# A change to a kernel

A Trainium2 kernel in Tile. Each change is traced through the code before it is run; then its result is given, and at the end why.

## The inputs

From the reference program:

~~~python
D_MODEL = 1024
BATCH = 1
SEQ = 2048
DEPTH = 1
DEC_BATCH = 8
DEC_SEQ = 1
PAST_LEN = 16384
PAGE_SIZE = 128
D_MIX = D_MODEL
C_CONV = D_MIX // 2
CONV_WIDTH = 31
DN_HEADS = 4
DN_DK = (D_MIX - C_CONV) // DN_HEADS
DN_DV = DN_DK
DN_QK = DN_HEADS * DN_DK
DN_V = DN_HEADS * DN_DV
QKV_COLS = 2 * DN_QK + DN_V
SHORT_CONV = 4
DN_CHUNK = 64
N_MEM = 256
MEM_HEADS = 4
MEM_HD = D_MODEL // MEM_HEADS
D_FF = -(-8 * D_MODEL // (3 * 256)) * 256
O_GLU_A = 0
O_GLU_B = C_CONV
O_QKV = 2 * C_CONV
O_Z = O_QKV + QKV_COLS
O_BETA = O_Z + DN_V
O_DECAY = O_BETA + DN_HEADS
IN_COLS = O_DECAY + DN_HEADS
kernel_name = 'hymba_conformer_gdn_memxattn_step'
~~~

The reference program's inputs, by name, type and shape:

~~~text
x_prompt: float32 [1, 2048, 1024]
x_sample: float32 [8, 1, 1024]
mem_prompt: float32 [1, 256, 1024]
cache_conv: float32 [1, 8, 30, 512]
state_short_conv: float32 [1, 8, 3, 1536]
state_delta: float32 [1, 8, 4, 128, 128]
cache_mem_k: float32 [1, 8, 256, 4, 256]
cache_mem_v: float32 [1, 8, 256, 4, 256]
norm_mix: float32 [1, 1024]
w_in: float32 [1, 1024, 3080]
conv_w: float32 [1, 31, 512]
conv_b: float32 [1, 512]
conv_ln_g: float32 [1, 512]
conv_ln_b: float32 [1, 512]
sc_w: float32 [1, 4, 1536]
a_log: float32 [1, 4]
dt_bias: float32 [1, 4]
dn_norm: float32 [1, 128]
w_out: float32 [1, 1024, 1024]
norm_mem_q: float32 [1, 1024]
norm_mem_kv: float32 [1, 1024]
w_mq: float32 [1, 1024, 1024]
w_mk: float32 [1, 1024, 1024]
w_mv: float32 [1, 1024, 1024]
w_mo: float32 [1, 1024, 1024]
norm_ffn: float32 [1, 1024]
w_gate: float32 [1, 1024, 2816]
w_up: float32 [1, 1024, 2816]
w_down: float32 [1, 2816, 1024]
norm_f: float32 [1024]
~~~

## The kernel

This version passes the check below. Parts that the changes do not touch are left out, as marked.

~~~python
from contextlib import ExitStack
import concourse.bass as bass
import concourse.tile as tile
from concourse import mybir
from concourse.masks import make_identity
from concourse._compat import with_exitstack
F32 = mybir.dt.float32
F32R = mybir.dt.float32r
AF = mybir.ActivationFunctionType
ALU = mybir.AluOpType
AX = mybir.AxisListType
P = 128
D = 1024
KC = D // P
SEQ = 2048
TB = 512
NB = SEQ // TB
NT = TB // P
DEC = 8
CC = 512
CW = 31
H = 4
DK = 128
QKV = 1536
SC = 4
NM = 256
MH = 4
MD = 256
DFF = 2816
NF = DFF // P
O_QKV = 1024
O_Z = 2560
O_BD = 3072
HALO = 32
NW = 8
NT2 = 31
NACT = 17
RES = 5
SZ = {}
DBG = {}
TRACE = ('dn_front', 'dn_chain', 'conv_block', 'norm_dram', 'norm_x', 'attend')
NRAW = 4
class Clock:
    def __init__(self):
        self.at = {"pe": 0.0, "act": 0.0, "dve": 0.0, "pool": 0.0, "sp": 0.0, "dma": 0.0}
        self.ready, self.used = {}, {}
        self.table = None
        self.ring, self.nbank = {}, {"mm": 3, "s": 3, "o": 1, "cv": 1}
        self.lost = {}
    def when(self, aps):
        return max([self.ready.get(a.name, 0.0) for a in aps], default=0.0)
    def bank_free(self, tag):
        names, n = self.ring.get(tag, []), self.nbank[tag]
        return self.used.get(names[-n], 0.0) + 60 if len(names) >= n else 0.0
    def run(self, eng, ns, ins, out, lat=70.0):
        t = max(self.at[eng], self.when(ins), self.ready.get("free " + out.name, 0.0))
        self.at[eng] = t + ns
        for a in ins:
            self.used[a.name] = max(self.used.get(a.name, 0.0), t + ns)
        self.ready[out.name] = max(self.ready.get(out.name, 0.0), t + ns + lat)
        return t
SETS = {AF.Sigmoid: "sigmoid", AF.Silu: "silu", AF.Exp: "exp"}
def elems(ap):
    n = 1
    for x in ap.shape[1:]:
        n *= x
    return n
class Engine:
    def __init__(self, real, name, clock):
        self.real, self.name, self.clock = real, name, clock
    def __getattr__(self, op):
        f = getattr(self.real, op)
        def call(**kw):
            r = f(**kw)
            ins = [v for k, v in kw.items() if k not in ("out", "accum_out") and hasattr(v, "name") and hasattr(v, "shape")]
            out = kw["out"]
            src = kw.get("in_", kw.get("in0"))
            n = max(elems(out), elems(src)) if src is not None else elems(out)
            if self.name == "act":
                ns = 55 + 0.84 * n + 93 * (len(ins) - 1) + (110 if kw.get("accum_out") is not None else 0)
                t = SETS.get(kw.get("func"))
                if t and t != self.clock.table:
                    self.clock.table = t
                    ns += 1290
            elif self.name == "dve":
                fast = op in ("tensor_copy", "tensor_scalar") and src.space != bass.MemoryType.PSUM
                ns = 65 + n * (6.2 if op == "reciprocal" else 0.53 if fast else 1.05)
            else:
# ... lines 89 to 94 left out
class Sched:
    def __init__(self, clock):
        self.clock = clock
        self.lanes = []
        self.busy = False
        self.room = {}
        self.hook = lambda: None
    @property
    def vt(self):
        return self.clock.at["pe"]
    def add(self, gen):
        lane = [gen, self.vt, gen.__name__]
        self.lanes.append(lane)
        return lane
# ... lines 109 to 121 left out
    def tick(self):
# ... lines 123 to 125 left out
        for lane in list(self.lanes):
            while lane[0] is not None and self.due(lane[1]):
                try:
                    if lane[2] in TRACE:
                        DBG.setdefault("tr", []).append((id(lane), lane[2], lane[0].gi_frame.f_lineno if lane[0].gi_frame else 0, self.vt))
                    w = next(lane[0])
                    if isinstance(w, (int, float)):
                        w = self.vt + max(w, 1.0)
                    elif not (isinstance(w, (tuple, list)) or callable(w)):
                        w = [w]
                    lane[1] = w
                except StopIteration:
                    lane[0] = None
                    self.lanes.remove(lane)
                if isinstance(lane[1], tuple) and lane[1][0] == "dve":
                    break
        self.busy = False
    def wait(self, until, why="wait"):
        while self.vt < until:
            if not self.busy:
                self.hook()
                self.tick()
            if self.vt < until:
                d = min(100.0, until - self.vt)
                self.clock.at["pe"] += d
                self.clock.lost[why] = self.clock.lost.get(why, 0.0) + d
    def until(self, cond, why):
        t0 = self.vt
        while not cond():
            assert not self.busy
            self.hook()
            self.tick()
            if not cond():
                self.clock.at["pe"] += 50.0
                k = why + f" {int(self.vt / 1e5)}"
                self.clock.lost[k] = self.clock.lost.get(k, 0.0) + 50
                if self.vt > t0 + 2e6:
                    raise RuntimeError((why, [(l[2], l[0].gi_frame.f_lineno) for l in self.lanes], self.room["t2"](), self.room["act"]()))
    def finish(self, *lanes):
        for lane in lanes:
            self.until(lambda: lane[0] is None, "finish " + lane[2])
def chain_of(*gens):
    for g in gens:
        yield from g
def bc(ap, axis, shape):
    return ap.unsqueeze(axis).broadcast_to(shape)
@with_exitstack
def hybrid_step(ctx: ExitStack, tc: tile.TileContext, i: dict, o: list):
    nc = tc.nc
    C = Clock()
    V, A, G = Engine(nc.vector, "dve", C), Engine(nc.scalar, "act", C), Engine(nc.gpsimd, "pool", C)
    GS = nc.gpsimd
    S = Sched(C)
    def dma(out, in_, after=0.0):
        nc.sync.dma_start(out=out, in_=in_)
        n = 4
        for x in out.shape:
            n *= x
        C.at["sp"] = max(C.at["sp"] + 60, C.when([in_]), after)
        C.at["dma"] = max(C.at["dma"], C.at["sp"] + 1100) + max(n / 360.0, 60.0)
        C.ready[out.name] = max(C.ready.get(out.name, 0.0), C.at["dma"] + 900)
        C.used[in_.name] = max(C.used.get(in_.name, 0.0), C.at["dma"])
    def mm(out, lhsT, rhs, start, stop, skip=False):
        n = elems(rhs)
        four = lhsT.dtype == F32 or n < 256
        if start:
            S.wait(max(C.when([lhsT, rhs]), C.ready.get("free " + out.name, 0.0)), out.name.split("_")[0])
        else:
            S.wait(C.when([lhsT, rhs]), out.name.split("_")[0])
        nc.tensor.matmul(out, lhsT, rhs, start=start, stop=stop)
        C.run("pe", 3 + max(n, 64) * (4 if four else 1) / 2.4, [lhsT, rhs], out, 90.0)
    def transpose(out, in_, identity):
        S.wait(max(C.when([in_]), C.ready.get("free " + out.name, 0.0)), out.name.split("_")[0])
        nc.tensor.transpose(out, in_, identity)
        C.run("pe", 110.0, [in_], out, 90.0)
    cst = ctx.enter_context(tc.tile_pool(name="cst", bufs=1))
    sm = ctx.enter_context(tc.tile_pool(name="sm", bufs=2))
    wpool = ctx.enter_context(tc.tile_pool(name="wpool", bufs=NW))
    rpool = ctx.enter_context(tc.tile_pool(name="rpool", bufs=NRAW))
    t2pool = ctx.enter_context(tc.tile_pool(name="t2pool", bufs=NT2))
    cpool = ctx.enter_context(tc.tile_pool(name="cpool", bufs=2))
    apool = ctx.enter_context(tc.tile_pool(name="apool", bufs=NACT))
    psum = ctx.enter_context(tc.tile_pool(name="psum", bufs=1, space=bass.MemoryType.PSUM))
    dram = ctx.enter_context(tc.tile_pool(name="dram", bufs=1, space=bass.MemoryType.DRAM))
    W2 = 520
    uid = [0]
    def nm(s):
        uid[0] += 1
        return f"{s}_{uid[0]}"
    live = {"t2": set(), "act": set()}
    S.room = {"t2": lambda: NT2 - len(live["t2"]), "act": lambda: NACT - len(live["act"])}
    def t2(name, shape=(P, TB)):
        n = 1
        for x in shape[1:]:
            n *= x
        t = t2pool.tile([P, W2], F32, tag="t2", name=nm(name))
        live["t2"].add(t.name)
        assert len(live["t2"]) <= NT2, sorted(live["t2"])
        v = t[: shape[0], :n]
        if len(shape) == 3:
            v = v.rearrange("p (a b) -> p a b", a=shape[1])
        return v
    def act(name):
        t = apool.tile([P, 2, TB + DEC], F32R, tag="act", name=nm(name))
        live["act"].add(t.name)
        assert len(live["act"]) <= NACT, sorted(live["act"])
        return t
    def drop(*tiles):
        for t in tiles:
            kind = "t2" if t.name in live["t2"] else "act"
            live[kind].remove(t.name)
    def need(kind, n):
        S.until(lambda: S.room[kind]() >= n, "need " + kind)
    def ps(name, tag="s", shape=(P, TB)):
        n = 1
        for x in shape[1:]:
            n *= x
        t = psum.tile([P, 512], F32, tag=tag, name=nm(name), bufs=C.nbank[tag])
        v = t[: shape[0], :n]
        C.ready["free " + v.name] = C.bank_free(tag)
        C.ring.setdefault(tag, []).append(v.name)
        if len(shape) == 3:
            v = v.rearrange("p (a b) -> p a b", a=shape[1])
        elif len(shape) == 4:
            v = v.rearrange("p (a b c) -> p a b c", a=shape[1], b=shape[2])
        return v
    def small(name, shape, tag=None, bufs=None):
        SZ[tag or name] = max(SZ.get(tag or name, 0), 4 * int(__import__("math").prod(shape[1:])) * (bufs or 2))
        return sm.tile(list(shape), F32, tag=tag or name, name=nm(name), bufs=bufs)
    def const(name, shape, dt=F32):
        SZ["c_" + name] = 4 * int(__import__("math").prod(shape[1:]))
        return cst.tile(list(shape), dt, tag=name, name=name)
# ... lines 258 to 267 left out
    LEV = (16, 32, 64)
# ... lines 269 to 278 left out
    GS.affine_select(
        out=id16[:, 0:256], in_=id16[:, 0:256], compare_op=ALU.not_equal, fill=1.0, base=0, pattern=[[1, 16], [-1, 16]],
        channel_multiplier=0,
    )
    ex = const("ex", [P, 13])
    GS.memset(ex[:, 0:4], 0.5)
    GS.memset(ex[:, 4:8], -1.0)
    GS.memset(ex[:, 8:13], -0.5)
    nhalf = ex[:, 8:12]
    vrow = t2("vrow", (P, P))
    rows, vcol_at = 0, {}
    for name in ("norm_mix", "norm_mem_q", "norm_mem_kv", "norm_ffn", "conv_b", "conv_ln_g", "conv_ln_b", "dn_norm", "norm_f"):
        a = i[name]
        n = a.shape[-1] // P
        src = a if len(a.shape) == 2 else a.unsqueeze(0)
        dma(vrow[rows : rows + n, :], src.rearrange("o (k p) -> (o k) p", p=P))
        vcol_at[name] = rows
        rows += n
    pv = ps("pv", shape=(P, P))
    transpose(pv[:, :rows], vrow[:rows, :], ident[:rows, :rows])
    vcol_t = const("vcol", [P, rows])
    V.tensor_copy(out=vcol_t, in_=pv[:, :rows])
    drop(vrow)
    def vcol(name, k):
        return vcol_t[:, vcol_at[name] + k : vcol_at[name] + k + 1]
    def vcols(name, n):
        return vcol_t[:, vcol_at[name] : vcol_at[name] + n]
    cw = const("cw", [P, 4, CW])
    crow = t2("crow", (CW, CC))
    dma(crow, i["conv_w"][0])
    pcw = ps("pcw", shape=(P, 4, CW))
    for k in range(4):
        transpose(pcw[:, k, :], crow[:, k * P : (k + 1) * P], ident[:CW, :CW])
    V.tensor_copy(out=cw, in_=pcw)
    drop(crow)
    scw = const("scw", [P, 12, SC])
    pcw = ps("pscw", shape=(P, 12, SC))
    for q in range(3):
        srow = t2("srow", (SC, CC))
        dma(srow, i["sc_w"][0, :, q * CC : (q + 1) * CC])
        for k in range(4):
            transpose(pcw[:, q * 4 + k, :], srow[:, k * P : (k + 1) * P], ident[:SC, :SC])
        drop(srow)
    V.tensor_copy(out=scw, in_=pcw)
    nea = const("nea", [P, H])
    dtb = const("dtb", [P, H])
    dma(nea, i["a_log"][0].partition_broadcast(P))
    dma(dtb, i["dt_bias"][0].partition_broadcast(P))
    A.activation(out=nea, in_=nea, func=AF.Exp)
    V.tensor_scalar(out=nea, in0=nea, scalar1=-1.0, scalar2=None, op0=ALU.mult)
    wbd = const("wbd", [P, KC, 16], F32R)
    wraw = t2("wraw", (P, KC, 8))
    dma(wraw, i["w_in"][0, :, O_BD : O_BD + 8].rearrange("(k p) c -> p k c", p=P))
    A.activation(out=wbd[:, :, 0:8], in_=wraw, func=AF.Copy)
    V.tensor_tensor(out=wbd[:, :, 8:16], in0=wraw, in1=wbd[:, :, 0:8].bitcast(F32), op=ALU.subtract)
    drop(wraw)
    halo = const("halo", [P, 12, 3])
    GS.memset(halo, 0.0)
    Sst = {}
    for h in range(H):
        Sst[h] = sm.tile([P, DK], F32, tag=f"S{h}", name=nm("S"), bufs=2)
        GS.memset(Sst[h], 0.0)
    uT = [dram.tile([P, HALO + SEQ], F32, tag=f"uT{k}", name=f"uT{k}") for k in range(4)]
    cvT = dram.tile([4, P, SEQ], F32, tag="cvT", name="cvT")
    catc = dram.tile([4, P, SEQ], F32, tag="catc", name="catc")
    catT = [catc[k] for k in range(4)] + [dram.tile([P, SEQ], F32, tag=f"catT{k}", name=f"catT{k}") for k in range(4, 8)]
    udone, cat_done = set(), set()
    kTd = dram.tile([8, P, NM], F32, tag="kTd", name="kTd")
    vd = dram.tile([NM, D], F32, tag="vd", name="vd")
    gcd = [dram.tile([NT, H, P], F32, tag=f"gcd{k}", name=f"gcd{k}") for k in range(NB)]
    NZ = 3
    zl = [dram.tile([32, 2064], F32, tag=f"zl{k}", name=f"zl{k}") for k in range(NZ)]
    zw = [dram.tile([32, 2064], F32, tag=f"zw{k}", name=f"zw{k}") for k in range(NZ)]
    qdd = dram.tile([DEC, D], F32, tag="qdd", name="qdd")
    zt = t2("zt", (P, 516))
    GS.memset(zt, 0.0)
    for k in range(4):
        dma(uT[k][:, 0:HALO], zt[:, 0:HALO])
    for k in range(NZ):
        dma(zw[k].rearrange("a b -> (a b)").rearrange("(p x) -> p x", p=P), zt)
    drop(zt)
    plan = []
    def cols(w, c0):
        for half in range(2):
            plan.append((w, "c", c0, half))
    def rows_(w, r0s, c0, wd=TB):
        for r in r0s:
            plan.append((w, "r", r, c0))
    STEPS = ("h0", "h1", "h2", "z0", "h3", "z1", "g0", "g1", "z2", "g2", "g3", "z3")
    for b in range(NB):
        for st in STEPS:
            k = int(st[1])
            if st[0] == "h":
                for g in (H, 0, 2 * H):
                    cols("w_in", O_QKV + (g + k) * P)
            elif st[0] == "z":
                cols("w_in", O_Z + k * P)
            else:
                cols("w_in", CC + k * P)
                cols("w_in", k * P)
    for w in ("w_mk", "w_mv"):
        for hf in range(2):
            rows_(w, range(KC), hf * TB)
    FG = [list(range(k, min(k + 4, NF))) for k in range(0, NF, 4)]
    for b in range(NB):
        for hf in range(2):
            rows_("w_out", (4, 5, 6, 7, 0, 1, 2, 3), hf * TB)
        for h in range(MH):
            for c in range(2):
                cols("w_mq", (2 * h + c) * P)
            plan.append(("kT", "k", h, 0))
            plan.append(("v", "v", h, 0))
        for hf in range(2):
            rows_("w_mo", range(KC), hf * TB)
        def gu(fs):
            for f in fs:
                cols("w_gate", f * P)
                cols("w_up", f * P)
        def dn_(fs):
            for hf in range(2):
                rows_("w_down", fs, hf * TB)
        gu(FG[0])
        for gi in range(len(FG)):
            if gi + 1 < len(FG):
                gu(FG[gi + 1])
            dn_(FG[gi])
    class WS:
        def __init__(self):
            self.ld = self.sp = self.gt = self.fr = 0
            self.raw, self.done, self.tiles = {}, {}, {}
            self.limit = 0
            self.pool_lo = True
        def load(self):
            j = self.ld
            w, kind, a, b_ = plan[j]
            r = rpool.tile([P, TB], F32, tag="raw", name=nm("raw"))
            fr = self.done.get(j - NRAW, 0.0)
            if kind == "c":
                src = i[w][0, b_ * TB : (b_ + 1) * TB, a : a + P].rearrange("(k p) c -> p k c", p=P)
                dma(r.rearrange("p (k c) -> p k c", k=4), src, fr)
            elif kind == "r":
                dma(r, i[w][0, a * P : (a + 1) * P, b_ : b_ + TB], fr)
            elif kind == "k":
                dma(r.rearrange("p (c m) -> p c m", c=2), kTd[2 * a : 2 * a + 2].rearrange("c p m -> p c m"))
            else:
                dma(r.rearrange("p (c e) -> p c e", c=2), vd[:, a * MD : (a + 1) * MD].rearrange("(c p) e -> p c e", p=P))
            self.raw[j] = r
            self.ld += 1
        def split(self):
            j = self.sp
            r = self.raw.pop(j)
            t = wpool.tile([P, 2, TB], F32R, tag="w", name=nm("w"))
            A.activation(out=t[:, 0, :], in_=r, func=AF.Copy)
            eng = G if self.pool_lo else V
            self.done[j] = 0.0
            eng.tensor_tensor(out=t[:, 1, :], in0=r, in1=t[:, 0, :].bitcast(F32), op=ALU.subtract)
            self.done[j] = C.ready[t.name]
            self.tiles[j] = t
            self.sp += 1
        def pump(self):
            while self.ld < min(len(plan), self.limit) and self.ld < self.sp + NRAW:
                self.load()
            while self.sp < self.ld and self.sp < self.fr + NW and C.when([self.raw[self.sp]]) <= S.vt:
                self.split()
                if self.ld < min(len(plan), self.limit) and self.ld < self.sp + NRAW:
                    self.load()
        def get(self, *key):
            j = self.gt
            assert plan[j] == key, (plan[j], key)
            self.pump()
            while self.sp <= j:
                if self.ld <= self.sp:
                    self.load()
                assert self.sp < self.fr + NW, "weight slots"
                self.split()
            self.gt += 1
            return self.tiles.pop(j)
        def free(self, n):
            self.fr += n
            self.pump()
    ws = WS()
    S.hook = ws.pump
    def tick():
        ws.pump()
        S.tick()
    def get_cols(w, c0):
        return [ws.get(w, "c", c0, half) for half in range(2)]
    def wk(wt, part, kc):
        return wt[kc // 4][:, part, (kc % 4) * P : (kc % 4 + 1) * P]
    def split_ps(src, dst_hi, dst_lo, scale=None):
        if scale is None:
            A.activation(out=dst_hi, in_=src, func=AF.Copy)
            V.tensor_tensor(out=dst_lo, in0=src, in1=dst_hi.bitcast(F32), op=ALU.subtract)
        else:
            A.activation(out=dst_hi, in_=src, func=AF.Copy, scale=scale)
            V.scalar_tensor_tensor(out=dst_lo, in0=src, scalar=scale, in1=dst_hi.bitcast(F32), op0=ALU.mult, op1=ALU.subtract)
    def spans_of(dec):
        return [(0, 256), (256, TB + DEC)] if dec else [(0, 256), (256, TB)]
    def parts(pts, dec):
        if dec:
            return [(pts[0], 0, 256), (pts[1][:, : TB - 256], 256, TB)], pts[1][:, TB - 256 :]
        return [(pts[0], 0, TB)], None
    def gemm_cols(name, wt, hT, dec=False):
        spans = spans_of(dec) if dec else [(0, TB)]
        pts = [ps(name, tag="mm", shape=(P, hi - lo)) for lo, hi in spans]
        for kc in range(KC):
            wh, wl = wk(wt, 0, kc), wk(wt, 1, kc)
            for w_, part in ((wh, 0), (wh, 1), (wl, 0)):
                for pt, (lo, hi) in zip(pts, spans):
                    mm(pt, w_, hT[kc][:, part, lo:hi], kc == 0 and w_ is wh and part == 0, kc == KC - 1 and w_ is wl)
            tick()
        ws.free(2)
        return parts(pts, dec)
    def gemm_first(name, wcs, hT, dec, half_ready):
        wts = [get_cols(w, c0) for w, c0 in wcs]
        if dec:
            allp = [[ps(name, tag="mm", shape=(P, hi - lo)) for lo, hi in spans_of(True)] for _ in wts]
        else:
            allp = []
            for _ in wts:
                pt = ps(name, tag="mm")
                allp.append([pt[:, 0:256], pt[:, 256:TB]])
                allp[-1].append(pt)
        for half, (lo, hi) in enumerate(spans_of(dec)):
            half_ready(half)
            for wt, pts in zip(wts, allp):
                for kc in range(KC):
                    wh, wl = wk(wt, 0, kc), wk(wt, 1, kc)
                    for w_, part in ((wh, 0), (wh, 1), (wl, 0)):
                        mm(pts[half], w_, hT[kc][:, part, lo:hi], kc == 0 and w_ is wh and part == 0, kc == KC - 1 and w_ is wl)
                    tick()
                if half:
                    ws.free(2)
        return [parts(pts if dec else [pts[2]], dec) for pts in allp]
    def dec_sum(out, pd_):
        V.tensor_reduce(out=out, in_=pd_.rearrange("p (l t) -> p t l", l=2), op=ALU.add, axis=AX.X)
    def rstd_of(ms, shape, name="rs"):
        r = small(name, shape)
        n = shape[1]
        G.tensor_tensor(out=r, in0=ms, in1=ex[: shape[0], 8:9].broadcast_to([shape[0], n]), op=ALU.pow)
        return r
    def norm_stats(xs):
        a2 = small("a2", [P, 2], bufs=4)
        j = t2("sqj")
        for hf in range(2):
            A.activation(out=j, in_=xs[hf], func=AF.Square, scale=1.0 / 32.0, accum_out=a2[:, hf : hf + 1])
        drop(j)
        m = small("ms", [P, 1], bufs=4)
        V.scalar_tensor_tensor(out=m, in0=a2[:, 0:1], scalar=1e-6, in1=a2[:, 1:2], op0=ALU.add, op1=ALU.add)
        r = small("rs1", [P, 1], bufs=4)
        G.tensor_tensor(out=r, in0=m, in1=ex[:, 8:9], op=ALU.pow)
        return r
    def norm_half(load, gain, half, res, packed=False):
        own = []
        for t in (2 * half, 2 * half + 1):
            xs, keep = yield from load(t)
            yield xs
            yield ("t2", 1 + (2 if keep else 0) + RES)
            r = norm_stats(xs)
            ys = [t2("xr") for _ in xs] if keep else xs
            yield r
# ... lines 540 to 565 left out
    def norm_dram(src, nt, gain, res, packed=False):
        def load(t):
            yield ("t2", 2 + RES)
            xs = []
            for hf in range(2):
                x = t2("xl")
                dma(x, src[t * P : (t + 1) * P, hf * TB : (hf + 1) * TB])
                xs.append(x)
            return xs, False
        for half in range(nt // 2):
            yield from norm_half(load, gain, half, res, packed)
    def halves(res):
        return lambda half: S.until(lambda: ("half", half) in res, "norm half")
    def tiny_bcast_rsqrt(sq, n, groups, scale, eps, name):
        pc = ps(name + "c", shape=(P, 1))
        for g, s_ in enumerate(sq):
            mm(pc[:n, :], s_, ones[:, 0:1], g == 0, g == len(sq) - 1)
        m = small("tbm", [P, 1], bufs=1)
        V.tensor_scalar(out=m[:n, :], in0=pc[:n, :], scalar1=scale, scalar2=eps, op0=ALU.mult, op1=ALU.add)
# ... lines 585 to 592 left out
    def dec_norm(gain, h):
        sq = small("dsq", [P, KC, DEC], bufs=1)
        V.tensor_tensor(out=sq, in0=xd, in1=xd, op=ALU.mult)
        yield sq
        pb = tiny_bcast_rsqrt([sq[:, k, :] for k in range(KC)], DEC, 1, 1.0 / D, 1e-6, "dn")
        V.tensor_tensor(out=h, in0=xd, in1=bc(pb, 1, [P, KC, DEC]), op=ALU.mult)
        V.tensor_tensor(out=h, in0=h, in1=bc(vcols(gain, KC), 2, [P, KC, DEC]), op=ALU.mult)
    def dec_ride(h, hT):
        for kc in range(KC):
            hi, lo = hT[kc][:, 0, TB : TB + DEC], hT[kc][:, 1, TB : TB + DEC]
            V.tensor_copy(out=hi, in_=h[:, kc, :])
            V.tensor_tensor(out=lo, in0=h[:, kc, :], in1=hi.bitcast(F32), op=ALU.subtract)
    def dec_split(h, hd):
        n = h.shape[1]
        V.tensor_copy(out=hd[:, :n, 0:DEC], in_=h)
        V.tensor_tensor(out=hd[:, :n, DEC:16], in0=h, in1=hd[:, :n, 0:DEC].bitcast(F32), op=ALU.subtract)
# ... lines 609 to 640 left out
    def softplus_g(x, shape, out):
        n = shape
        def s_(name):
            return small("sp" + name, n)
# ... lines 645 to 663 left out
        nb_ = nea[: n[0]]
        if len(n) == 3:
            nb_ = bc(nb_, 1, n)
        V.tensor_tensor(out=out, in0=q, in1=nb_, op=ALU.mult)
# ... lines 668 to 773 left out
        )
        V.tensor_tensor(out=bdd[:, 4:8], in0=bdd[:, 4:8], in1=dtb[:DEC], op=ALU.add)
        softplus_g(bdd[:, 4:8], [DEC, 4], eb[:, 0:4])
        A.activation(out=eb[:, 0:4], in_=eb[:, 0:4], func=AF.Exp)
        dgx = small("dgx", [DEC, 8, DEC], bufs=1)
        V.tensor_tensor(
            out=dgx, in0=bc(ident[:DEC, :DEC], 1, [DEC, 8, DEC]), in1=bc(eb, 2, [DEC, 8, DEC]), op=ALU.mult
        )
        yield dgx
        peb = ps("peb", shape=(P, 64))
        mm(peb, ones[:DEC, :], dgx.rearrange("p a b -> p (a b)"), True, True)
        ebb = small("ebb", [P, 8, DEC], bufs=1)
        V.tensor_copy(out=ebb, in_=peb.rearrange("p (a b) -> p a b", b=DEC))
        kb = small("kb", [P, 4, DEC], bufs=1)
        V.tensor_tensor(out=kb, in0=qkv[:, 4:8, :], in1=ebb[:, 4:8, :], op=ALU.mult)
        kn = small("kn", [P, 4, DEC], bufs=1)
        V.scalar_tensor_tensor(
            out=kn, in0=qkv[:, 4:8, :], scalar=-1.0, in1=ebb[:, 0:4, :], op0=ALU.mult, op1=ALU.mult
        )
        V.tensor_scalar(out=qkv[:, 0:4, :], in0=qkv[:, 0:4, :], scalar1=float(DK) ** -0.5, scalar2=None, op0=ALU.mult)
        yield ("t2", 1 + RES)
        pvt = ps("pvt", shape=(DEC, TB))
        for h in range(H):
            transpose(pvt[:, h * P : (h + 1) * P], qkv[:, 8 + h, :], ident)
        vt = t2("vt", (DEC, TB))
        V.tensor_copy(out=vt, in_=pvt)
        yield vt
        osb = small("osb", [P, H, DEC], bufs=1)
        for b in range(DEC):
            yield ("t2", 2 + RES)
            st = t2("st", (P, H, DK))
            dma(st, i["state_delta"][0, b].rearrange("h k v -> k h v"))
            knb = t2("knb", (P, H, DK))
            oh = small("oh", [DEC, P], bufs=1)
            G.tensor_copy(out=oh, in_=ident[:DEC, b : b + 1].broadcast_to([DEC, P]))
            G.tensor_copy(out=knb, in_=kn[:, :, b : b + 1].broadcast_to([P, H, DK]))
            yield [st, knb, oh]
            pd_ = ps("pdd", shape=(P, TB))
            mm(pd_, oh, vt, True, False)
            for h in range(H):
                mm(pd_[:, h * DK : (h + 1) * DK], knb[:, h, :], st[:, h, :], False, h == H - 1)
            G.tensor_tensor(out=st, in0=st, in1=ebb[:, 0:4, b : b + 1].broadcast_to([P, H, DK]), op=ALU.mult)
            for h in range(H):
                V.scalar_tensor_tensor(
                    out=st[:, h, :], in0=pd_[:, h * DK : (h + 1) * DK], scalar=kb[:, h, b : b + 1], in1=st[:, h, :],
                    op0=ALU.mult, op1=ALU.add,
                )
            dma(o[9][0, b].rearrange("h k v -> k h v"), st)
            yield st
            po = ps("pod", shape=(P, H))
            for h in range(H):
                mm(po[:, h : h + 1], st[:, h, :], qkv[:, h, b : b + 1], True, True)
            V.tensor_copy(out=osb[:, :, b], in_=po)
            drop(st, knb)
        drop(vt)
        sq2 = small("sqd2", [P, H * DEC], bufs=1)
        V.tensor_tensor(out=sq2.rearrange("p (c b) -> p c b", b=DEC), in0=osb, in1=osb, op=ALU.mult)
        yield sq2
        pb_ = tiny_bcast_rsqrt([sq2], 32, 1, 1.0 / DK, 1e-6, "ro")
        V.tensor_tensor(out=osb, in0=osb, in1=pb_.rearrange("p (c b) -> p c b", b=DEC), op=ALU.mult)
        V.scalar_tensor_tensor(out=osb, in0=osb, scalar=vcol("dn_norm", 0), in1=zd, op0=ALU.mult, op1=ALU.mult)
        V.tensor_copy(out=hd_cat[:, 4:8, 0:DEC], in_=osb)
        V.tensor_tensor(out=hd_cat[:, 4:8, DEC:16], in0=osb, in1=hd_cat[:, 4:8, 0:DEC].bitcast(F32), op=ALU.subtract)
    def scalars(b, hT, res):
        yield ("t2", 1 + RES)
        pb_ = ps("pbd", shape=(16, TB))
        for kc in range(KC):
            for part in range(2):
                mm(pb_, wbd[:, kc, :], hT[kc][:, part, 0:TB], kc == 0 and part == 0, kc == KC - 1 and part == 1)
        bdf = t2("bdf", (16, TB))
        A.activation(out=bdf, in_=pb_, func=AF.Copy)
        yield bdf
        pb_ = ps("pbt", shape=(P, NT, 16))
        for t in range(NT):
            transpose(pb_[:, t, :], bdf[:, t * P : (t + 1) * P], ident[:16, :16])
        drop(bdf)
        bds = small("bds", [P, NT, 16])
        A.activation(out=bds, in_=pb_, func=AF.Copy)
        bd2 = small("bd2", [P, NT, 8])
        V.tensor_tensor(out=bd2, in0=bds[:, :, 0:8], in1=bds[:, :, 8:16], op=ALU.add)
        beta = small("beta", [P, NT, H])
        A.activation(out=beta, in_=bd2[:, :, 0:4], func=AF.Sigmoid)
        xdt = small("xdt", [P, NT, H])
        V.tensor_tensor(out=xdt, in0=bd2[:, :, 4:8], in1=bc(dtb, 1, [P, NT, H]), op=ALU.add)
        g = small("g", [P, NT, H])
        yield xdt
        softplus_g(xdt, [P, NT, H], g)
        yield g
        pg = ps("pg", shape=(P, 2, NT * H))
        gv = g.rearrange("p t h -> p (t h)")
        mm(pg[:, 0, :], um, gv, True, True)
        mm(pg[:, 1, :], ones, gv, True, True)
        gcol = small("gcol", [P, NT, H])
        V.tensor_copy(out=gcol, in_=pg[:, 0, :].rearrange("p (t h) -> p t h", h=H))
        gl = small("gl", [P, NT, H])
        V.tensor_tensor(out=gl, in0=pg[:, 1, :].rearrange("p (t h) -> p t h", h=H), in1=gcol, op=ALU.subtract)
        neg = small("neg", [P, NT, H])
        A.activation(out=neg, in_=gcol, func=AF.Exp)
        V.tensor_scalar(out=neg, in0=neg, scalar1=-1.0, scalar2=None, op0=ALU.mult)
        egl = small("egl", [P, NT, H])
        A.activation(out=egl, in_=gl, func=AF.Exp)
        egt = small("egt", [P, NT, H])
        A.activation(out=egt, in_=pg[:, 1, :].rearrange("p (t h) -> p t h", h=H), func=AF.Exp)
        yield gcol
        yield ("t2", 1 + RES)
        pr = ps("pgr", shape=(NT * H, P))
        transpose(pr, gcol.rearrange("p t h -> p (t h)"), ident)
        gr = t2("gr", (NT * H, P))
        V.tensor_copy(out=gr, in_=pr)
        dma(gcd[b].rearrange("t h p -> (t h) p"), gr)
        drop(gr)
        res.update(beta=beta, g=g, gcol=gcol, neg=neg, egl=egl, egt=egt)
    def conv_unit(ct, b):
        um_ = cpool.tile([P, TB + CW - 1], F32, tag="cu", name=nm("cu"))
        dma(um_, uT[ct][:, HALO + b * TB - (CW - 1) : HALO + (b + 1) * TB])
        yield um_
        acc = ps("cacc", tag="cv")
        A.activation(out=acc, in_=um_[:, 0:TB], func=AF.Identity, scale=cw[:, ct, 0:1], bias=vcol("conv_b", ct))
        for k in range(1, CW):
            V.scalar_tensor_tensor(
                out=acc, in0=um_[:, k : k + TB], scalar=cw[:, ct, k : k + 1], in1=acc, op0=ALU.mult, op1=ALU.add
            )
            yield ("dve", 700)
        yield ("t2", 1 + RES)
        res = t2("cres")
        A.activation(out=res, in_=acc, func=AF.Copy)
        dma(cvT[ct, :, b * TB : (b + 1) * TB], res)
        drop(res)
    def conv_block(b):
        for ct in range(4):
            yield lambda: (ct, b) in udone
            yield from conv_unit(ct, b)
        for t in range(NT):
            sl = slice(b * TB + t * P, b * TB + (t + 1) * P)
            yield ("t2", 3 + RES)
            xi = t2("lnx", (P, 4, P))
            dma(xi, cvT[:, :, sl].rearrange("c p t -> p c t"))
            yield xi
            yield ("ps", "s")
            pt = ps("lnp")
            for ct in range(4):
                transpose(pt[:, ct * P : (ct + 1) * P], xi[:, ct, :], ident)
            st = small("lnst", [P, 6])
            V.bn_stats(out=st, in_=pt)
            mv = small("lnmv", [P, 2])
            V.bn_aggr(out=mv, in_=st)
            rr = small("lnr", [P, 1])
            V.tensor_scalar(out=rr, in0=mv[:, 1:2], scalar1=1e-5, scalar2=None, op0=ALU.add)
            G.tensor_tensor(out=rr, in0=rr, in1=ex[:, 8:9], op=ALU.pow)
            x = t2("lnx")
            V.tensor_scalar(out=x, in0=pt, scalar1=mv[:, 0:1], scalar2=rr, op0=ALU.subtract, op1=ALU.mult)
            yield x
            yield ("ps", "s")
            pt = ps("lnq")
            for ct in range(4):
                transpose(pt[:, ct * P : (ct + 1) * P], x[:, ct * P : (ct + 1) * P], ident)
            y = t2("lny", (P, 4, P))
            for ct in range(4):
                A.activation(
                    out=y[:, ct, :], in_=pt[:, ct * P : (ct + 1) * P], func=AF.Silu, scale=vcol("conv_ln_g", ct),
                    bias=vcol("conv_ln_b", ct),
                )
            dma(catc[:, :, sl].rearrange("c p t -> p c t"), y)
            drop(xi, x, y)
            yield 1
        cat_done.add(("c", b))
    def short_conv(pts, ch):
        need("t2", 2)
        raw = t2("raw", (P, TB + 3))
        acc = t2("acc")
        for pt, lo, hi in pts:
            A.activation(out=raw[:, 3 + lo : 3 + hi], in_=pt, func=AF.Copy)
            A.activation(out=acc[:, lo:hi], in_=pt, func=AF.Copy, scale=scw[:, ch, 3:4])
        G.tensor_copy(out=raw[:, 0:3], in_=halo[:, ch, :])
        G.tensor_copy(out=halo[:, ch, :], in_=raw[:, TB : TB + 3])
        for k in range(3):
            V.scalar_tensor_tensor(
                out=acc, in0=raw[:, k : k + TB], scalar=scw[:, ch, k : k + 1], in1=acc, op0=ALU.mult, op1=ALU.add
            )
        drop(raw)
        A.activation(out=acc, in_=acc, func=AF.Silu)
        return acc
    def cs(c):
        return slice(c * P, (c + 1) * P)
    u1s = [const(f"u1_{k}", [P, NT, P]) for k in range(1)]
    n_u1 = [0]
    for u_ in u1s:
        GS.memset(u_, 0.0)
    def z_full(z):
        f = z.rearrange("a b -> (a b)").rearrange("(c x) -> c x", c=NT)
        return f[:, 0 : P * P].rearrange("c (r i) -> r c i", i=P)
    def z_diag(z):
        return z[:, 0:2048].rearrange("p (j i) -> p j i", i=P)[:, :, 0:16]
    def base_inverse(x, w, tmp_):
        G.tensor_copy(out=w, in_=id16)
        V.tensor_scalar(out=w[:, 1:256:34], in0=x[:, 1:256:34], scalar1=-1.0, scalar2=None, op0=ALU.mult)
        for s in (2, 4, 8):
            nb = 8 // s
            def blk(y, r, c):
                y = y.rearrange("p (b x) -> p b x", x=2 * s * 17)[:, :, 0 : 2 * s * 16]
                return y.rearrange("p b (i j) -> p b i j", j=16)[:, :, r * s : (r + 1) * s, c * s : (c + 1) * s]
            tmp = tmp_[:, : nb * s * s * s].rearrange("p (b i j k) -> p b i j k", b=nb, i=s, j=s)
            q = small("biq", [32, 64], bufs=1)[:, : nb * s * s].rearrange("p (b i j) -> p b i j", b=nb, i=s)
            for step in range(2):
                l_ = blk(w, 0, 0) if step == 0 else q
                r_ = (blk(x, 0, 1) if step == 0 else blk(w, 1, 1)).rearrange("p b k j -> p b j k")
                if nb > s:
                    for i_ in range(s):
                        V.tensor_tensor(
                            out=tmp[:, :, i_], in0=bc(l_[:, :, i_, :], 2, [32, nb, s, s]), in1=r_, op=ALU.mult
                        )
                else:
                    for b_ in range(nb):
                        V.tensor_tensor(
                            out=tmp[:, b_], in0=bc(l_[:, b_], 2, [32, s, s, s]), in1=bc(r_[:, b_], 1, [32, s, s, s]), op=ALU.mult
                        )
                for b_ in range(nb):
                    V.tensor_reduce(
                        out=q[:, b_] if step == 0 else blk(w, 0, 1)[:, b_], in_=tmp[:, b_], op=ALU.add, axis=AX.X,
                        negate=step == 1,
                    )
                yield ("dve", 1500)
    def dn_front(h, b, kT, qT, vT, sc, prev, out):
        yield lambda: "beta" in sc and (prev is None or "pre" in prev)
        yield ("t2", 6 + RES)
        yield kT
        beta, gcol, egl = (sc[k][:, :, h] for k in ("beta", "gcol", "egl"))
        rb = t2("rb", (P, NT, P))
        dma(rb, gcd[b][:, h, :].partition_broadcast(P))
        ssq = small("ssq", [P, 8])
        pk = ps("pk", shape=(P, NT, P))
        for c in range(NT):
            transpose(pk[:, c, :], kT[:, cs(c)], ident)
        kd = t2("kd", (P, NT, P))
        V.tensor_tensor(out=kd, in0=pk, in1=bc(egl, 2, [P, NT, P]), op=ALU.mult)
        for c in range(NT):
            j = small("chj", [P, DK])
            A.activation(out=j, in_=pk[:, c, :], func=AF.Square, accum_out=ssq[:, c : c + 1])
        yield qT
        pq = ps("pq", shape=(P, NT, P))
        for c in range(NT):
            transpose(pq[:, c, :], qT[:, cs(c)], ident)
        for c in range(NT):
            j = small("chj", [P, DK])
            A.activation(out=j, in_=pq[:, c, :], func=AF.Square, accum_out=ssq[:, 4 + c : 5 + c])
        s12 = small("s12", [P, 12], bufs=3)
        V.tensor_scalar(out=s12[:, 0:4], in0=ssq[:, 0:4], scalar1=1e-6, scalar2=None, op0=ALU.add)
        V.tensor_scalar(out=s12[:, 4:12], in0=ssq, scalar1=1e-6, scalar2=None, op0=ALU.add)
        G.tensor_tensor(out=s12, in0=s12, in1=ex[:, 0:12], op=ALU.pow)
        brk = small("brk", [P, NT], bufs=3)
        G.tensor_tensor(out=brk, in0=s12[:, 4:8], in1=beta, op=ALU.mult)
        du = t2("du", (P, NT, P))
        for c in range(NT):
            V.scalar_tensor_tensor(
                out=du[:, c, :], in0=rb[:, c, :], scalar=gcol[:, c : c + 1], in1=mneg, op0=ALU.subtract, op1=ALU.add
            )
        A.activation(out=du, in_=du, func=AF.Exp)
        qg = rb.rearrange("p a b -> p (a b)")
        A.activation(out=qg, in_=qg, func=AF.Exp)
        G.tensor_tensor(out=qg, in0=qg, in1=qT, op=ALU.mult)
        yield [vT, s12]
        pv_ = ps("pvv", shape=(P, NT, P))
        for c in range(NT):
# ... lines 1037 to 1058 left out
        at = t2("at", (P, NT, P))
# ... lines 1060 to 1067 left out
        W = t2("W", (P, NT, P))
        dma(W, z_full(zw[z]))
        yield W
        yield lambda: prev is None or "done" in prev
        pt = ps("ptw", shape=(P, NT, P))
        for c in range(NT):
# ... lines 1074 to 1078 left out
        for s in LEV:
            def left(x):
                return x.rearrange("p c (b e s) -> p c b e s", e=2, s=s)[:, :, :, 0, :]
# ... lines 1082 to 1096 left out
            W = t2("W", (P, NT, P))
# ... lines 1098 to 1101 left out
    def dn_chain(h, b, f, zh, sc, prev, out):
        yield lambda: "done" in f and (prev is None or "done" in prev)
        neg, egt = sc["neg"][:, :, h], sc["egt"][:, :, h]
        kT, kd, vn, W, at, qg, s12, brk = (f[k] for k in ("kT", "kd", "vn", "W", "at", "qg", "s12", "brk"))
        po = ps("po", tag="o", shape=(P, NT, DK))
        m4 = small("m4", [P, NT])
        for c in range(NT):
# ... lines 1109 to 1123 left out
            Sn = sm.tile([P, DK], F32, tag=f"S{h}", name=nm("S"), bufs=2)
# ... lines 1125 to 1145 left out
        out["done"] = True
        yield lambda: h in zh
        zs = zh[h]
        yield [osc, zs]
# ... lines 1150 to 1154 left out
        drop(osc, zs)
        cat_done.add((h, b))
    def conv_tail(k, sg):
        yield sg
        yield ("t2", 1)
        pn = ps("pnc", shape=(CW - 1, P))
        transpose(pn, sg[:, TB - (CW - 1) :], ident)
        nr = t2("nr", (CW - 1, P))
        V.tensor_copy(out=nr, in_=pn)
        dma(o[2][0, 0, :, k * P : (k + 1) * P], nr)
        drop(nr, sg)
    def short_tail():
        for q in range(3):
            yield ("t2", 1)
            pn = ps("pns", shape=(3, 4, P))
            for k in range(4):
                transpose(pn[:, k, :], halo[:, q * 4 + k, :], ident)
            nr = t2("nr3", (3, 4, P))
            V.tensor_copy(out=nr, in_=pn)
            dma(o[3][0, 0, :, q * TB : (q + 1) * TB], nr.rearrange("p a b -> p (a b)"))
            drop(nr)
            yield 500
    def mem_kt(kv, hf, mt):
        yield kv
        yield ("t2", 1)
        pt = ps("pkt", shape=(P, 4, P))
        for k in range(4):
            transpose(pt[:, k, :], kv[:, k * P : (k + 1) * P], ident)
        kt = t2("kt", (P, 4, P))
        V.tensor_copy(out=kt, in_=pt)
        dma(kTd[hf * 4 : hf * 4 + 4, :, mt * P : (mt + 1) * P].rearrange("c p m -> p c m"), kt)
        drop(kv, kt)
        ktn.append(1)
    ktn = []
    xt_ = {}
    def load_x(b):
        yield ("t2", 8 + RES)
        xs = []
        for t in range(NT):
            xs.append([t2("x") for _ in range(2)])
            for hf in range(2):
                dma(xs[t][hf], xp[b * TB + t * P : b * TB + (t + 1) * P, hf * TB : (hf + 1) * TB])
        xt_[b] = xs
    def cat_prep(b, res):
        order = [4, 5, 6, 7, 0, 1, 2, 3]
        for kc in order:
            if kc < 4:
                yield lambda: ("c", b) in cat_done
            else:
                yield lambda: (kc - 4, b) in cat_done
            yield ("t2", 1 + RES)
            c = t2("cat")
# ... lines 1207 to 1215 left out
    def xsrc(b):
        return xp[b * TB : (b + 1) * TB, :]
# ... lines 1218 to 1223 left out
    def first_half(half):
        S.until(lambda: ("half", half) in hT, "norm half")
        if half and b == 0:
            S.until(lambda: hdn_ready, "decode norm")
            dec_ride(hdn, hT)
    for b in range(NB):
# ... lines 1230 to 1232 left out
        for st in STEPS:
            k = int(st[1])
            if st[0] == "h":
                need("t2", 4)
                got = []
                for g in (H, 0, 2 * H):
                    ch = g + k
                    if st == "h0" and g == H:
                        [(pts, dp)] = gemm_first("hd", [("w_in", O_QKV + ch * P)], hT, dec, first_half)
                        S.add(scalars(b, hT, sc))
# ... lines 1243 to 1260 left out
            else:
# ... lines 1262 to 1273 left out
                dma(uT[k][:, HALO + b * TB : HALO + (b + 1) * TB], sg)
                udone.add((k, b))
                if b == NB - 1:
                    S.add(conv_tail(k, sg))
                else:
                    drop(sg)
            if st == "h2" and b + 1 < NB:
                S.add(norm_dram(xsrc(b + 1), NT, "norm_mix", hTn))
            if st == "g0" and b + 1 == NB:
                S.add(norm_dram(i["mem_prompt"][0], 2, "norm_mem_kv", hTn, True))
            if st == "h0":
# ... lines 1285 to 1293 left out
    S.add(load_x(0))
    S.until(lambda: ("half", 0) in mT, "mem norm")
    for wi, w in enumerate(("w_mk", "w_mv")):
        for hf in range(2):
# ... lines 1298 to 1324 left out
    def dec_out(pd_, hf, first):
        if first:
            if hf == 0:
                need("t2", 2)
                dacc[:] = [t2("dacc", (16, TB)), t2("dacc", (16, TB))]
            V.tensor_copy(out=dacc[hf], in_=pd_)
        else:
            V.tensor_tensor(out=dacc[hf], in0=pd_, in1=dacc[hf], op=ALU.add)
    def dec_fold():
        yield dacc
        pt = ps("decf", shape=(P, KC, 16))
        for k in range(KC):
            transpose(pt[:, k, :], dacc[k // 4][:, (k % 4) * P : (k % 4 + 1) * P], ident[:16, :16])
        drop(*dacc)
        t_ = small("decrt", [P, KC, DEC], bufs=1)
        V.tensor_reduce(out=t_, in_=pt.rearrange("p c (l t) -> p c t l", l=2), op=ALU.add, axis=AX.X)
        V.tensor_tensor(out=xd, in0=xd, in1=t_, op=ALU.add)
    def norm_x(xs, done, gain, res):
        def load(t):
            yield lambda: t in done
            return xs[t], True
        for half in range(2):
            yield from norm_half(load, gain, half, res)
    def rows3(pt, lh, wt, first, last):
        mm(pt, lh[:, 0], wt[:, 0, :], first, False)
        mm(pt, lh[:, 0], wt[:, 1, :], False, False)
        mm(pt, lh[:, 1], wt[:, 0, :], False, last)
    def dec2(pd_, hd, wt, first, last):
        mm(pd_, hd, wt[:, 0, :], first, False)
        mm(pd_, hd, wt[:, 1, :], False, last)
    def add_x(xs, t, hf, pt):
        V.tensor_tensor(out=xs[t][hf], in0=pt, in1=xs[t][hf], op=ALU.add)
    def rows_gemm(w, lhs, order, xs, done, hd=None):
        pts = [ps("rg", tag="mm" if t < 3 else "s") for t in range(NT)]
        pd_ = ps("decr", shape=(16, TB)) if hd is not None else None
        for n_, kc in enumerate(order):
            wt = ws.get(w, "r", kc, 0)
            S.until(lambda: kc in lhs, "operand " + w)
            for t in range(NT):
                rows3(pts[t], lhs[kc][:, :, t * P : (t + 1) * P], wt, n_ == 0, n_ == KC - 1)
# ... lines 1365 to 1367 left out
            ws.free(1)
        S.until(lambda: xs(), "x")
        xs = xs()
        for t in range(NT):
# ... lines 1372 to 1402 left out
        cv = i["cache_mem_v"][0].rearrange("b m h e -> b m (h e)")
# ... lines 1404 to 1518 left out
    def finish_x(b, xs, done):
        for t in range(NT):
            yield lambda: t in done
            yield xs[t]
            yield ("t2", 1)
            r = norm_stats(xs[t])
            yield r
            for hf in range(2):
                V.scalar_tensor_tensor(out=xs[t][hf], in0=xs[t][hf], scalar=r, in1=gf[hf], op0=ALU.mult, op1=ALU.mult)
                dma(o[0][0, b * TB + t * P : b * TB + (t + 1) * P, hf * TB : (hf + 1) * TB], xs[t][hf])
            drop(*xs[t])
    NW_ATT = 1
    CAT = [4, 5, 6, 7, 0, 1, 2, 3]
    lda = None
    for b in range(NB):
        done = set()
        hq = {}
        if b:
            S.until(lambda: b in xt_, "x tiles")
        if b in xt_:
            S.add(norm_x(xt_[b], done, "norm_mem_q", hq))
        else:
            def later(b=b, done=done, hq=hq):
                yield lambda: b in xt_
                yield from norm_x(xt_[b], done, "norm_mem_q", hq)
            S.add(later())
        if b == 0:
            S.until(lambda: ldm[0] is None, "decode mixer")
        rows_gemm("w_out", cat, CAT, lambda: xt_.get(b), done, hd_cat if b == 0 else None)
        xs = xt_[b]
        if b == 0:
            ldq = S.add(chain_of(dec_fold(), dec_norm("norm_mem_q", hdn)))
        ride = b == NW_ATT
        def q_ready(half):
            S.until(lambda: ("half", half) in hq, "norm half")
            if half and ride:
                dec_ride(hdn, hq)
        oT, att = {}, []
        for h in range(MH):
# ... lines 1558 to 1562 left out
            for c in range(2):
                if c == 1 and att:
                    S.finish(att[-1])
                pts, dp = pre[c] if c in pre else gemm_cols("mq", get_cols("w_mq", (2 * h + c) * P), hq, ride)
# ... lines 1567 to 1583 left out
        S.add(norm_x(xs, done, "norm_ffn", hf_))
        rows_gemm("w_mo", oT, list(range(KC)), lambda: xs, done, hd_o if b == 2 else None)
        fdec = b == NB - 1
        if b == 2:
# ... lines 1588 to 1590 left out
        def f_ready(half):
            S.until(lambda: ("half", half) in hf_, "norm half")
            if half and fdec:
                dec_ride(hdn, hf_)
        def gate_up(fs):
            for f in fs:
                gu = None
                if f == 0 and not fdec:
                    gu = gemm_first("pgate", [("w_gate", 0), ("w_up", 0)], hf_, False, f_ready)
                elif f == 0:
# ... lines 1601 to 1606 left out
                if fdec:
                    A.activation(out=sg[:, TB:], in_=dp, func=AF.Silu)
                pts, dp = gu[1] if gu and len(gu) > 1 else gemm_cols("pup", get_cols("w_up", f * P), hf_, fdec)
                for pt, lo, hi in pts:
                    V.tensor_tensor(out=sg[:, lo:hi], in0=pt, in1=sg[:, lo:hi], op=ALU.mult)
                if fdec:
                    V.tensor_tensor(out=sg[:, TB:], in0=dp, in1=sg[:, TB:], op=ALU.mult)
                    da = sm.tile([P, 1, 16], F32R, tag="dact", name=nm("dact"), bufs=9)
# ... lines 1615 to 1625 left out
        def down(fs):
            for hf in range(2):
                wt = [ws.get("w_down", "r", f, hf * TB) for f in fs]
                pd_ = ps("decr", shape=(16, TB)) if fdec else None
                for t in range(NT):
                    pt = ps("dn", tag="mm")
                    for n_, f in enumerate(fs):
                        rows3(pt, hact[f][:, :, t * P : (t + 1) * P], wt[n_], n_ == 0, n_ == len(fs) - 1)
                        if t == NT - 1:
                            if fdec:
                                dec2(pd_, dact[f][:, 0, :], wt[n_], n_ == 0, n_ == len(fs) - 1)
                            ws.free(1)
                        tick()
                    add_x(xs, t, hf, pt)
                    if fs is FG[-1] and hf:
                        fin.add(t)
                if fdec:
# ... lines 1643 to 1646 left out
        gate_up(FG[0])
        for gi in range(len(FG)):
            if gi + 1 < len(FG):
                gate_up(FG[gi + 1])
            if gi == len(FG) - 2 and b + 1 < NB:
                cat = {}
                S.add(cat_prep(b + 1, cat))
# ... lines 1654 to 1662 left out
    for hf in range(2):
        py = ps("py", shape=(DEC, TB))
# ... lines 1665 to 1669 left out
        drop(yr)
    S.until(lambda: not S.lanes, "end")
    DBG.update(at=C.at, lost=C.lost, ready=C.ready)
_INS = [
# ... lines 1674 to 1677 left out
_OUTS = [
# ... lines 1679 to 1681 left out
def kernel(**inputs):
# ... lines 1683 to 1689 left out
    for name in _INS:
        a = _np.ascontiguousarray(inputs[name])
        arrays[f"in_{name}_dram"] = a
        ins[name] = nc.dram_tensor(f"in_{name}_dram", a.shape, _mybir.dt.from_np(a.dtype), kind="ExternalInput").ap()
    for k, shape in enumerate(_OUTS):
        outs.append(nc.dram_tensor(f"out_{k}_dram", shape, F32, kind="ExternalOutput").ap())
    with _tile.TileContext(nc) as tc:
        hybrid_step(tc, ins, outs)
    r = _run(nc, [arrays], core_ids=[0])
    return tuple(r.results[0][f"out_{k}_dram"] for k in range(len(_OUTS)))
~~~

## The check

Each version is built for the chip and then run in the instruction-level simulator with its race detector on. The run must end, and the outputs must be finite and agree with the reference within bounds. A version can fail by a data race, a semaphore race, a deadlock, NaN or inf, wrong values, a read of memory that it has not written, or a refusal by the build. The simulator fills memory that was never written with NaN and refuses most reads of bytes that still belong to an earlier tile. Tile gives a tile its slot at its first write; tiles of one tag take their slots in the order in which the code first writes them, while other ready work may be reordered; a deadlock over slots is found when the kernel is built.

## Change 1, to the kernel above

~~~diff
--- before.py
+++ after.py
@@ -406,7 +406,7 @@
         def __init__(self):
             self.ld = self.sp = self.gt = self.fr = 0
             self.raw, self.done, self.tiles = {}, {}, {}
-            self.limit = 0
+            self.limit = len(plan)
             self.pool_lo = True
         def load(self):
             j = self.ld
@@ -901,8 +901,9 @@
         drop(res)
     def conv_block(b):
         for ct in range(4):
-            yield lambda: (ct, b) in udone
+            yield lambda: (ct, b) in udone and (b == 0 or ("u", b - 1) in cat_done)
             yield from conv_unit(ct, b)
+        cat_done.add(("u", b))
         for t in range(NT):
             sl = slice(b * TB + t * P, b * TB + (t + 1) * P)
             yield ("t2", 3 + RES)
~~~

### Trace

1. Hunk by hunk.
 - `self.limit = len(plan)` replaces `self.limit = 0` in `WS.__init__`. It gates both load conditions in `pump`, so it touches tags `raw` (4 slots) and `w` (8 slots), the `dma` queue, and the DRAM tiles `kTd` and `vd` through plan kinds "k" and "v".
 - `conv_block` gains a second condition: `b == 0 or ("u", b - 1) in cat_done`. It touches tags `cu` (2 slots) and `cv` (1 bank).
 - `cat_done.add(("u", b))` is a new Python set entry after the four units.

2. First trips of `pump` with the new limit. `plan` is filled before `ws = WS()`, so `len(plan)` is the full count. At ld = sp = fr = 0, `self.ld < self.sp + NRAW` permits j = 0, 1, 2, 3 and stops. `split` of j = 0 runs when `C.when([self.raw[self.sp]]) <= S.vt`; it reads r on ScalarE and again in the subtract, then sp = 1 and j = 4 may load. Can raw 4 be first written before raw 0's last reader is issued? No: both readers are issued inside `split`, before `self.sp += 1`.

3. The `w` slots. Splits stop at `self.sp < self.fr + NW`, so with fr = 0 j = 0..7 fill 8 slots. j = 8 needs fr ≥ 1. In `gemm_cols`, `ws.free(2)` comes after all matmuls on the pair, and in `gemm_first` after the second half. The slot's new first write therefore stands after its old readers in code order. `get` asserts the same bound and pops by index. With at most 8 split and 4 raw, ld reaches fr + 12 at most.

4. Are the early operands legal and written? Entries 0 to 11 are kind "c" on `w_in`, an ExternalInput. The split operands are SBUF on ScalarE and GpSimd (`pool_lo` is True); neither touches PSUM, which the Trainium skill forbids to GpSimd. This closes.

5. Can "k" or "v" be loaded before `kTd` and `vd` are written? Each mixer block has four h steps of 6 entries, four z steps of 2 and four g steps of 4: 48, so 192 over four blocks. `w_mk` and `w_mv` add 4 × 8 = 32, giving 224. `w_out` takes 224..239, two `w_mq` column groups 240..243, and ("kT", "k", 0, 0) is 244; "v" is 245. With ld ≤ fr + 12, j = 244 can be loaded only at fr ≥ 233, nine frees into `w_out`. All `w_mk` and `w_mv` entries have been consumed by then.

6. The `mem_kt` lanes still need kv ready and `("t2", 1)`, the smallest reserve among the printed lanes. Before fr reaches 233 the code passes `S.until(lambda: ldm[0] is None, "decode mixer")`, and `rows_gemm` waits for each cat operand, whose lane asks for `1 + RES`. Those waits tick the lanes. The writes of `vd` are among lines left out. Before block 0 is consumed the reach is only 12 entries. The printed lines give no early read, although the unseen part leaves a residue.

7. The guard. For b = 0, ct = 0 the condition is `(0, 0) in udone and True`. For b = 1 it waits for `("u", 0)`, added after unit 3 of block 0 has issued its final copy out of `acc`. Does it matter? `acc` has tag `cv`, one bank, and its 30 accumulate steps yield between them. If a unit of block 1 began between them, its first write would need a bank whose old readers come later in code. The new condition excludes exactly that, across blocks.

8. Can the guard stop for ever? Block 0 needs only `udone` for (0..3, 0), added by the mixer's own g steps, and t2 room. No printed wait makes block 0's units depend on block 1's conv. Block 3 follows by 0 → 1 → 2 → 3. The lambda reads the generator's own parameter `b`, so no late binding applies.

9. Does ("u", b) collide with another key? Readers test `("c", b)` and `(kc - 4, b)`, an integer first. "u" matches neither. `("c", b)` is still added at the end.

10. Changed virtual timing. Early prefetch shifts ScalarE, GpSimd and DMA estimates, so lanes interleave differently. `base_inverse` keeps `biq` (1 slot) across yields; `dn_front` waits for `"pre" in prev`, but where "pre" is set lies in left-out lines. Room for t2 is requested before allocation and `pump` takes no t2 tile. Real ordering comes from tracked accesses, not from `Clock`.

11. Weighing. No fault follows. The riskiest new access is the prefetch of `kTd` at index 244, bounded by `self.sp < self.fr + NW` and `self.ld < self.sp + NRAW` to fr ≥ 233. The one-bank `cv` hazard that shifted timing could expose is closed by `("u", b - 1) in cat_done`. The forecast is a pass, with doubt left by hidden lines and lane timing.

Verdict before the run: it passes the check (chance of passing: 85 in 100).

### Result

The version passed the check.

## Why change 1 passed

A near version deadlocked:

~~~text
DeadlockException: Deadlock detected!
Tile cacc_1604_7884 (needed by I-7885, InstActivation from kernel.py::74) is waiting for a slot of tag 'cv' of pool 'psum' (bufs=1); all of that tag's slots are held by cacc_1476_7338.
Tile cu_1983_9641 (needed by I-9642, InstDMACopy from kernel.py::180) is waiting for a slot of tag 'cu' of pool 'cpool' (bufs=2); all of that tag's slots are held by cu_1586_7802, cu_1978_9622.
Tile po_2051_9893 (needed by I-9975, InstMatmult from kernel.py::195) is waiting for a slot of tag 'o' of pool 'psum' (bufs=1); all of that tag's slots are held by po_1967_9570.
[cut]
~~~

From that version to this one:

~~~diff
--- before.py
+++ after.py
@@ -902,6 +902,7 @@
     def conv_block(b):
         for ct in range(4):
-            yield lambda: (ct, b) in udone
+            yield lambda: (ct, b) in udone and (b == 0 or ("u", b - 1) in cat_done)
             yield from conv_unit(ct, b)
+        cat_done.add(("u", b))
         for t in range(NT):
             sl = slice(b * TB + t * P, b * TB + (t + 1) * P)
~~~

The riskiest place is `acc = ps("cacc", tag="cv")`: tag `cv` has one bank, and `conv_unit` gives up control after each of its 30 accumulate steps. Inside one `conv_block` lane this is safe, because `yield from conv_unit(ct, b)` issues the last read of `acc`, the copy into `res`, before the next unit begins. Two lanes are not safe.

The near version waited only on `(ct, b) in udone`, so the next block's lane could start while the earlier one was mid-unit. Its message shows this: `cacc_1604_7884` waits for the only `cv` slot, held by `cacc_1476_7338`. The new tile's first write, a ScalarE activation, was then issued ahead of the old tile's remaining accesses, the last of them a ScalarE copy. That these belong to adjacent blocks is likely; the message does not name the lanes. The waits on `cu` and `po` are likely knock-on.

The added `("u", b - 1) in cat_done` admits block b only after `cat_done.add(("u", b))` ran for the block before, after its fourth unit. The rule comes from the stated slot order and the message: a tag's next first write must not stand before accesses that free its slot where those accesses depend on that write or on work held behind it, as through the slot order of another tag.

The kernel with `self.limit = 0` passed without this guard. Likely only its lane timing kept the blocks apart; the deciding timing lines are not all printed.

On a chip. No chip run of this version is shown, and a pass in the simulator leaves that open.

The trace in hindsight. The forecast was right. Step 7 decided it: one `cv` bank, 30 yielding accumulate steps, and a guard that keeps a second block's unit out. The counts hold: 48 entries per mixer block, 192, then 224, "k" at 244, fr at least 233 before its load. Step 6 left the writes of `vd` open, since those lines are left out; step 10 likewise left "pre" open. The pass settles that this build has no slot cycle and no bad read of `kTd` or `vd` in the simulator.

To carry over. When a change alters the pacing of interleaved generator lanes, check each tag with few slots whose tile lives across a yield, and find the condition that keeps a second lane from first-writing that tag before the first lane has issued its last access.
